# A change to a kernel

A Trainium2 kernel in raw Bass. Each change is traced through the code before it is run; then its result is given, and at the end why.

## The inputs

From the reference program:

~~~python
D_MODEL = 1024
BATCH = 1
SEQ = 512
DEPTH = 2
CHUNK = 64
Q_BLOCK = 128
PLE_DIM = 256
MIX_WIDTH = D_MODEL // 2
POOL_WINDOWS = (2, 4, 8, 16)
POOL_GROUPS = len(POOL_WINDOWS)
POOL_GROUP_DIM = MIX_WIDTH // POOL_GROUPS
CONV_WIDTH = 3
ATTN_HEADS = 4
ATTN_HEAD_DIM = MIX_WIDTH // (2 * ATTN_HEADS)
ATTN_V_DIM = 2 * ATTN_HEAD_DIM
ATTN_QK_WIDTH = ATTN_HEADS * 2 * ATTN_HEAD_DIM
ATTN_V_WIDTH = ATTN_HEADS * ATTN_V_DIM
N_BRANCHES = 3
D_IN = 4 * MIX_WIDTH + 2 * ATTN_QK_WIDTH + ATTN_V_WIDTH + N_BRANCHES * D_MODEL
D_FF = 4 * D_MODEL
EPS = 1e-6
NEG_INF = -1e30
GRID_W = 64
CTX_LEN = 256
N_EVEN = (DEPTH + 1) // 2
N_ODD = DEPTH // 2
N_MOD = 6
D_FF_2 = 4 * D_MODEL
HEAD_DIM = D_MODEL // 16
MLA_HEADS = 8
MLA_NOPE = HEAD_DIM
MLA_ROPE = HEAD_DIM // 2
MLA_V = HEAD_DIM
MLA_Q_LORA = 3 * D_MODEL // 8
MLA_KV_LORA = D_MODEL // 4
GQA_HEADS = 8
GQA_KV_HEADS = 2
GQA_DIM = HEAD_DIM
ATTN_IN = sum(ATTN_PARTS)
MIX_WIDTH_2 = MLA_HEADS * MLA_V + GQA_HEADS * GQA_DIM
def setup_inputs(seed=0):
    out = dict(first_inputs(seed))
    for name, value in second_inputs(seed + 1).items():
        if name != "x":
            out[name + "_2"] = value
    return out
def setup_inputs(seed=0):
    import zlib
    import numpy as np
    out = dict(_drawn_inputs(seed))
    spreads = {}
    factors = {'lam_q1': 4.707,
     'lam_q2': 3.337,
     'norm_ple_g': 3.513,
     'ctx_2': 7.004,
     'norm2_g_2': 8.0,
     'a_q_a_g_2': 8.0,
     'a_w_q_b_2': 5.865,
     'a_kv_a_g_2': 8.0,
     'a_q_norm_g_2': 33.458,
     'a_k_norm_g_2': 32.538,
     'h_f_freq_2': 25.332,
     'final_g_2': 2.736,
     'h_w_in_2': 3.159,
     'h_conv_w_2': 3.365,
     'h_conv_b_2': 8.0,
     'h_f_w1_2': 3.28,
     'h_f_w2_2': 3.31,
     'h_f_b2_2': 3.405,
     'h_f_w3_2': 3.234,
     'h_f_b3_2': 7.055,
     'h_f_w4_2': 3.024,
     'h_skip_2': 8.0,
     'h_w_out_2': 3.19}
    for name, (base, spread) in spreads.items():
        noise = np.random.default_rng([zlib.crc32(name.encode()), seed]).standard_normal(out[name].shape)
        drawn = base * np.exp(spread * noise) if base else spread * noise
        out[name] = jnp.asarray(drawn.astype(out[name].dtype))
    for name, factor in factors.items():
        out[name] = (out[name] * factor).astype(out[name].dtype)
    return out
~~~

## The kernel

This version passes the check below. Parts that the changes do not touch are left out, as marked.

~~~python
import math
from contextlib import ExitStack
import numpy as np
import concourse.bass as bass
from concourse import mybir
F32 = mybir.dt.float32
FR = mybir.dt.float32r
ALU = mybir.AluOpType
ACT = mybir.ActivationFunctionType
AXX = mybir.AxisListType.X
S = 512
D = 1024
NC = 256
EPS = 1e-6
RAWN = 2048
RAWS = 2
PLACES = 3
# ... lines 18 to 35 left out
    for name, l, _, k in param_layout():
# ... lines 37 to 63 left out
def tables():
# ... lines 65 to 73 left out
    M = [np.concatenate([np.full((64, S), x), table(f, 8)], 0) for f, x in ((np.cos, 1.0), (np.sin, 0.0))]
    M = [np.concatenate([m, np.zeros((32, S))], 0) for m in M]
# ... lines 76 to 84 left out
    hi, lo = math.log(1e-2) / 0.3, math.log(1e-2) / 1.5
# ... lines 86 to 100 left out
    parts = [x.reshape(4, 128, 17).transpose(1, 0, 2).reshape(128, 68) for x in (f, fh, f - fh)]
# ... lines 102 to 167 left out
    mlp(3, 1, "mlp_w1_2", "mlp_w2_2")
    return out
SHARED = {name: sem for sem, names in {
# ... lines 171 to 178 stand in the diff
        self.value, self.count, self.owner, self.bank, self.place = {}, {}, {}, {}, {}
        self.counted = False
class Lane:
# ... lines 182 to 187 left out
    def then_inc(self, sem, key, by=1):
        at = SHARED.get(sem, sem)
        if self.eng is None:
            n = self.book.count[at] = self.book.count.get(at, 0) + by
            assert (sem, key) not in self.book.value, (sem, key)
            assert at == sem or self.book.owner.setdefault(at, self.name) == self.name, (sem, key)
            self.book.value[sem, key] = n
        else:
            self.ins.then_inc(self.sems[at], by)
        self.sig = (sem, key)
        return self
    def wait_ge(self, sem, key):
        if self.eng is None:
            return
        n, at = self.book.value[sem, key], SHARED.get(sem, sem)
        if self.held.get(at, 0) < n:
            self.eng.wait_ge(self.sems[at], n)
            self.held[at] = n
    def settle(self):
        if self.sig is None:
            self.steps += 1
            self.then_inc(self.name + "_step", self.steps)
        self.wait_ge(*self.sig)
# ... lines 211 to 214 left out
    def activation(self, out, in_, func, **kw):
        return self.put(self.eng and self.eng.activation(out, in_, func, **kw))
    def tensor_tensor(self, out, a, b, op):
        return self.put(self.eng and self.eng.tensor_tensor(out, a, b, op))
    def tensor_scalar(self, out, a, s1, s2, op0, op1=None):
# ... lines 220 to 238 left out
    def take(self, lane, *freed):
        i = self.n % len(self.places)
        for e in self.free[i]:
            lane.wait_ge(*e)
        self.free[i] = freed
        self.n += 1
        return self.places[i]
def allocate(nc, ctx):
    _, NP = param_columns()
    def sb(name, shape, dt=F32):
        return ctx.enter_context(nc.sbuf_tensor(name, shape, dt))
# ... lines 250 to 255 left out
    for name in ("UH", "UL"):
# ... lines 257 to 260 left out
    FA, FB = twice("FA", "FB", [128, 14336])
    Hs, HB = twice("Hs", "HB", [128, 8, S])
    return dict(
        FA=FA, FB=FB, Hs=Hs, HB=HB, **stream,
        raw=sb("raw", [128, RAWS * RAWN]), wh=sb("wh", [128, PLACES * RAWN], FR),
        wl=sb("wl", [128, PLACES * RAWN], FR),
        RH=sb("RH", [128, 8, S], FR), RL=sb("RL", [128, 8, S], FR),
        SC=sb("SC", [128, 4, 528]), PB=sb("PB", [128, 2304]), PR=sb("PR", [128, NP]),
        CO=sb("CO", [128, sum(CWIDTH)]), ST=sb("ST", [128, 8, 8]), MOD=sb("MOD", [128, 2, 48, 2]),
        RQ=sb("RQ", [128, 36]), MC=sb("MC", [128, 32]), XS=sb("XS", [128, 32]), SH=sb("SH", [128, 8, 2], FR),
        PS=ctx.enter_context(nc.psum_tensor("PS", [128, 8 * 512], F32)))
VM, KG, GV, GQ, KM, QM, PT, TM = 0, 3072, 4608, 5376, 7424, 8960, 9984, 13056
TG = QM
# ... lines 274 to 279 stand in the diff
FILL_AT = {n: i for i, n in enumerate([n for n in range(16) if n % 4][:11])}
BLOCKS2 = [(h + x, q) for h in range(0, 16, 2) for q in range(4) for x in range(2)]
STEPS = [(0, 0), (0, 1), (1, 0), (1, 1)]
CHUNKS2 = [(s, 2, q, j) for q in range(4) for s in ("up", "dn") for j in range(4)]
# ... lines 284 to 287 left out
    return ("b_ev", (i, 1)) if BLOCKS2[i][0] >= 8 and i % 2 else ("b_ed", i)
MODS_AT = [{c: i for i, c in enumerate((3, 4, 5, 6, 7, 12, 13, 14) + tuple(range(15, 31)))}, {4 + i: i for i in range(24)}]
HIDDEN_AT = {1 + 2 * n: n for n in range(3)}
# ... lines 291 to 296 stand in the diff
    at, _ = param_columns()
    Hs, UH, UL, raw, wh, wl, RH, RL, FA, SC, PB, PR, CO, ST, MOD, MC, XS, SH, PS = (bufs[n] for n in (
        "Hs", "UH", "UL", "raw", "wh", "wl", "RH", "RL", "FA", "SC", "PB", "PR", "CO", "ST", "MOD", "MC", "XS", "SH", "PS"))
    FB, HB, RQ, UHP, ULP = bufs["FB"], bufs["HB"], bufs["RQ"], bufs["UHP"], bufs["ULP"]
    wall = aps["wall"]
    book = Book()
    index = {x[0]: i for i, x in enumerate(plan)}
    halves_of = [i for i, x in enumerate(plan) if x[4]]
    ring = [i for i in halves_of if plan[i][4] is True]
    place = {i: s for s, i in enumerate(ring)}
    def before(i):
        return place[i] if i in place else place[next(x for x in ring if x > i)]
    co, o = {}, 0
    for n, w in zip(CONSTS, CWIDTH):
# ... lines 311 to 316 left out
    def ps(key, n=512, p=128, o=0):
        b = book.bank[key] if book.counted else 0
        return PS[0:p, 512 * b + o:512 * b + o + n]
# ... lines 320 to 322 left out
    def fa(o, n, p=128):
        return FA[0:p, o:o + n]
    def fat(o, k, n=512):
        return FA[:, o + k * n:o + (k + 1) * n]
    def sc(i, a=16, b=528, p=128):
        return SC[0:p, i, a:b]
# ... lines 329 to 340 left out
    def whole(tag):
        i = index[tag]
        return raw[0:plan[i][2], (i % RAWS) * RAWN:(i % RAWS) * RAWN + plan[i][3]]
    def pair(tag, o, n=128):
        if tag == ("cs",):
            return FB[:, CS + o:CS + o + n], FB[:, CS + 2048 + o:CS + 2048 + o + n]
        if tag == ("ct",):
            return HB[:, o:o + n], HB[:, 2048 + o:2048 + o + n]
        i = index[tag]
        a = (place[i] % PLACES) * RAWN + o
        return (wh[0:plan[i][2], a:a + n], wl[0:plan[i][2], a:a + n])
# ... lines 352 to 360 left out
    def hid(M, k):
        return R(k) if M == 3 else U(k)
# ... lines 363 to 375 left out
        return fa(KM, 512) if n in (2, 5) else SSQ
# ... lines 377 to 405 left out
    X_LAST = {1: ("ao", 0, 7), 2: ("up", 0, 3, 7), 3: ("dn", 0, 3, 7), 4: ("ao", 1, 7), 5: ("up", 1, 3, 7),
              6: ("gv", 0), 7: ("gv", 1), 8: ("up", 2, 3, 7), 9: ("iv", 3, 1, 3)}
# ... lines 408 to 418 left out
    FIRST = {0: ("qk", 0, 0), 1: ("up", 0, 0, 0), 3: ("qk", 1, 0), 4: ("up", 1, 0, 0), 7: ("up", 2, 0, 0), 8: ("hw", 0), 9: ("up", 3, 0, 0)}
    def queries(h):
        x = 512 * (h % 2)
        return ULP[0:96, 2048 + x:2560 + x] if h // 2 % 2 else FA[0:96, QM + x:QM + x + 512]
# ... lines 423 to 428 stand in the diff
        return lambda k: MOD[:, M - 2, 40 + k, 0:1]
    def tensor_program(p):
        spare = list(range(8))
        freed = {b: () for b in range(8)}
        def take(key, *frees, of=range(8), held=False):
            b = next(x for x in spare if x in of)
            spare.remove(b)
            if not held:
                spare.append(b)
            for e in freed[b]:
                p.wait_ge(*e)
            freed[b] = frees
            book.bank[key] = b
            return b
        def release(*keys):
            for key in keys:
                spare.append(book.bank[key])
        def three(out, pair_w, pair_x, start, stop):
            (a, b), (x, y) = pair_w, pair_x
            p.matmul(out, a, x, start, False)
            p.matmul(out, a, y, False, False)
            return p.matmul(out, b, x, False, stop)
        def group(key, out, items):
            n = len(items)
            for i, (w, x, made) in enumerate(items):
                for e in made:
                    p.wait_ge(*e)
                three(out, w, x, i == 0, i == n - 1)
            p.then_inc("sum", key)
        def from_x(tag, keys, frees, n, of=range(8), by_tile=False):
# ... lines 459 to 519 left out
        def square_sums(n):
            take(("ms", n), ("rs", n) if n < 10 else ("ms", n))
            out = ps(("ms", n))
            if n in WHOLE:
                p.wait_ge("ssq", (n, 7))
# ... lines 525 to 528 left out
            p.wait_ge("ssq", (n, 6))
# ... lines 530 to 535 left out
        def last_sums(tiles):
# ... lines 537 to 539 left out
            if first:
                p.wait_ge("ssq", (10, 6))
# ... lines 542 to 558 left out
        def filters(c):
            if c in HIDDEN_AT:
# ... lines 561 to 567 left out
                else:
                    p.wait_ge("w23", 0)
                    p.wait_ge("hid", n - 1)
# ... lines 571 to 573 left out
            if c in SPECTRA_AT:
# ... lines 575 to 577 left out
                for f in range(2):
                    for x in range(2):
                        key = ("fs", s, f, x, par)
                        if t4 % 2 == 0:
                            take(key, ("fs_k" if par else "fs_c", (s, f, x)), held=True)
                        p.wait_ge("f_lo", (s, x, t4))
                        three(ps(key), pair(("cs",), 1024 * x + 256 * t4 + 128 * f), taps(x), t4 % 2 == 0, t4 % 2 == 1)
# ... lines 585 to 594 left out
            if c in TAPS_AT:
# ... lines 596 to 598 left out
                for d in range(2):
                    key = ("ft", s, t4, d)
                    take(key, ("f_tap", (s, t4, d)))
# ... lines 602 to 610 stand in the diff
                    if first:
                        first_x(("up", M, q, j), keys, frees, n)
                    else:
                        from_x(("up", M, q, j), keys, frees, n, by_tile=n in (7, 9) and q == 0 and j == 1)
                    if M == 2:
                        filters(8 * q + j)
                for j in range(4):
                    tag = ("dn", M, q, j)
                    p.wait_ge("w_lo", tag)
                    for m in range(2):
                        key = ("dn", M, q, 2 * j + m)
                        take(key, ("h_dn", (M, q, 2 * j + m)))
                        if (M, q, j, m) == (3, 3, 3, 1):
                            for k in range(8):
                                p.wait_ge("r_lo", (M, q, k))
                                three(ps(key), pair(tag, 256 * k + 128 * m), hid(M, k), k == 0, k == 7)
# ... lines 627 to 629 left out
                            continue
                        group(key, ps(key), [(pair(tag, 256 * k + 128 * m), hid(M, k), [("r_lo", (M, q, k))]) for k in range(8)])
                    if M == 2:
                        filters(8 * q + 4 + j)
        def layer(l):
# ... lines 635 to 682 left out
            p.wait_ge("raw%d" % (index["pw", l] % RAWS), ("pw", l))
            for i in range(4):
# ... lines 685 to 687 left out
                p.matmul(ps(key), whole(("pw", l))[:, 128 * i:128 * i + 128], fat(LM, i), True, True).then_inc("sum", key)
# ... lines 689 to 724 left out
            def fill(f, head=None):
# ... lines 726 to 747 left out
                for m in range(2):
                    key = ("bo", l, br, 2 * j + m)
                    take(key, ("bo_v", (l, br, 2 * j + m)), of=range(7))
                    part = "ya" if br == 0 else "yb"
# ... lines 752 to 815 left out
            group(key + (0,), ps(key + (0,), NC), [(pair(tag, stride * k + o), C(k), [("c_lo", k)]) for k in range(8)])
# ... lines 817 to 827 left out
        def second_attention():
# ... lines 829 to 924 left out
                        group(key, ps(key, w), [(pair(tag, 288 + 128 * k), pairf(768 * k + o, w), [("kv_lo", (i, k))]) for k in range(2)])
# ... lines 926 to 928 left out
                    group(key, ps(key, 512, 96), [(pair(tag, 96 * k, 96), pairf(1536 + 512 * k, 512), [("cq_lo", k)]) for k in range(3)])
# ... lines 930 to 954 left out
            def b_scores(*blocks):
# ... lines 956 to 967 left out
                def part(i, o, w):
                    qa, ka, _, _ = operands(i)
                    b = 1024 * (i % 2)
                    p.matmul(PS[:, b + o:b + o + w], qa, ka[:, o:o + w], True, True)
                    if o:
                        p.then_inc("sum", ("bs", i))
                    elif early_max(i):
                        p.then_inc("sum", ("bh", i))
# ... lines 976 to 1048 left out
        def hyena():
            low, high = range(4), range(4, 8)
            def chunk(j):
                tag = ("hw", j)
                keys = [tag + (m,) for m in range(2)]
# ... lines 1054 to 1080 left out
            def inverse(s, f, of=low):
                p.wait_ge("w_lo", ("ct",))
                for k in range(4):
                    key = ("ib", s, f, k)
                    take(key, ("iv_s", (s, f, k)), of=of)
                    for par in range(2):
                        for x in range(2):
                            p.wait_ge("y_lo" if par == 0 else "y_lo_g", (s, f, x))
# ... lines 1089 to 1092 left out
            def out_part(j, ks):
                p.wait_ge("w_lo", ("ho", j))
                for m in range(2):
# ... lines 1096 to 1098 left out
                    for k in ks:
                        p.wait_ge("ym_lo", k)
# ... lines 1101 to 1165 left out
    def scalar_program(a):
        done = [0]
        two = Turns([0, 1])
        def w_hi(tag, ahead=1):
            while done[0] < len(halves_of) and before(halves_of[done[0]]) <= place[index[tag]] + ahead:
                i = halves_of[done[0]]
                t = plan[i][0]
                a.wait_ge("raw%d" % (i % RAWS), t)
                if t == ("cs",):
                    a.wait_ge("sum", ("bv", 63))
                elif t == ("ct",):
                    a.wait_ge("spill", 0)
# ... lines 1178 to 1185 stand in the diff
            else:
                a.wait_ge("sum", X_LAST[n] if n != 3 or k < 4 else ("pr", 0, 7))
            if n == 7:
# ... lines 1189 to 1191 left out
            a.activation(X(n, k)[0], Hs[:, k, :], ACT.Copy, scale=gain(n, k)).then_inc("e_hi", (n, k))
        def stream(n, k):
# ... lines 1194 to 1196 left out
            if k == 0:
# ... lines 1198 to 1207 left out
                a.activation(SSQ, Hs[:, 0, :], ACT.Square).then_inc("h_sq", (n, 0))
                return
            freed = ("ssq", (n, k)) if k < 7 or n in WHOLE else ("sum", ("ms", n))
            s = book.place["sq", n, k] = two.take(a, freed)
            a.activation(sc(s), Hs[:, k, :], ACT.Square).then_inc("h_sq", (n, k))
# ... lines 1213 to 1217 left out
        def norm_hi(n, second=None, shift=None):
            for k in range(8):
# ... lines 1220 to 1226 left out
                else:
                    a.wait_ge("sum", {0: ("qk", 0, 3), 3: ("qk", 1, 3), 7: ("up", 2, 0, 1), 8: ("hw", 0, 1), 9: ("up", 3, 0, 1)}[n])
                if shift is None:
                    a.activation(X(n, k)[0], scr(("u", n, k)), ACT.Copy).then_inc("u_hi", (n, k))
# ... lines 1231 to 1244 left out
        def filters(c):
            if c in HIDDEN_AT:
# ... lines 1247 to 1252 left out
                a.activation(y, y, ACT.Sin).then_inc("hid", n)
                if n == 2:
                    a.settle()
                    a.activation(FB[:, HID:HID + 512], y, ACT.Copy).then_inc("hid_hi", 0)
            if c in SPECTRA_AT:
                s, t4 = SPECTRA_AT[c]
                if t4 == 1:
                    a.wait_ge("sum", ("fs", s, 1))
                    for f in range(2):
                        if s:
                            a.wait_ge("k_out%d" % f, s - 1)
                        for x in range(2):
                            a.activation(spectrum(f, x)[0], ps(("fs", s, f, x, 0)), ACT.Copy).then_inc("fs_c", (s, f, x))
# ... lines 1266 to 1270 left out
            if c in TAPS_AT:
                s, t4 = TAPS_AT[c]
                before = (s, t4 - 1) if t4 else (s - 1, 3)
                a.wait_ge("f_tap", (s, t4, 1))
                if before[0] < 0:
                    a.wait_ge("r_lo", (2, 0, 1))
                else:
                    a.wait_ge("f_ssq", before)
                    a.wait_ge("sum", ("fs",) + before)
                if t4 == 0 and s:
                    a.wait_ge("sum", ("fn", s - 1))
                a.activation(sc(2) if t4 else FQ, fa(QR, 512), ACT.Square)
                a.activation(sc(3), fa(QR + 512, 512), ACT.Square).then_inc("f_sq", (s, t4))
                if t4 == 0:
                    a.wait_ge("f_qr", s)
                for x in range(2):
                    a.activation(taps(x)[0], fa(QR + 512 * x, 512), ACT.Copy).then_inc("f_hi", (s, x, t4))
# ... lines 1288 to 1294 stand in the diff
                            x = scr(("relu", M, q, k))
                            a.activation(x, x, ACT.Square).then_inc("r_sq", (M, q, k))
                            a.settle()
                        else:
                            if q == 0 and j == 0:
# ... lines 1300 to 1302 left out
                                a.activation(x, x, ACT.Relu, bias=ST[:, 5, k:k + 1]).then_inc("r_relu", (M, q, k))
                            else:
                                a.wait_ge("sum", ("up", M, q, k))
                                s = book.place["relu", M, q, k] = two.take(a, ("r_lo", (M, q, k)))
                                x = sc(s)
                                a.activation(x, ps(("up", M, q, k)), ACT.Relu).then_inc("r_relu", (M, q, k))
                            a.wait_ge("r_sq", (M, q, k))
                        if q:
                            a.wait_ge("sum", ("dn", M, q - 1, 7))
                        else:
                            a.wait_ge("sum", (("wo", 0, 7), ("wo", 1, 7), ("aw", 7), ("ho", 7))[M])
                        a.activation(hid(M, k)[0], x, ACT.Copy).then_inc("r_hi", (M, q, k))
                    if M == 2:
                        filters(8 * q + j)
                    if M < 2 and q == 0 and j == 0:
                        for v in range(2 - M):
# ... lines 1319 to 1324 stand in the diff
                    if M == 2:
                        filters(8 * q + 4 + j)
        def layer(l):
# ... lines 1328 to 1331 left out
            hn = Turns([0, 1, 2, 3], ("u_lo", (n, 6)), ("u_lo_g", (n, 7)))
# ... lines 1333 to 1335 left out
            for k in range(8):
# ... lines 1337 to 1340 left out
                a.activation(sc(s), fat(LQ if k < 4 else LK, k % 4), ACT.Square).then_inc("hn_sq", (l, k))
# ... lines 1342 to 1350 left out
            for t in range(4):
                a.wait_ge("sum", ("v", l, 1, t))
                a.activation(fa(LV + 512 * t, 512), ps(("v", l, t)), ACT.Copy).then_inc("v", (l, t))
            for j in range(2):
                w_hi(("pa", l, j))
                for k in (2 * j, 2 * j + 1):
# ... lines 1357 to 1359 left out
                    a.activation(fat(LM, k), ps(("pa", l, k)), ACT.Copy).then_inc("pa_o", (l, k))
            for j in range(2):
                w_hi(("cx", l, j))
                for k in (2 * j, 2 * j + 1):
                    a.wait_ge("sum", ("cx", l, k))
                    a.activation(fat(LG, k), ps(("cx", l, k)), ACT.Copy).then_inc("cx", (l, k))
            for j in range(2):
                w_hi(("cc", l, j))
            for k in range(4):
# ... lines 1369 to 1371 left out
                a.activation(RH[:, k, :], scr(("ya", l, k)), ACT.Copy).then_inc("part_hi", ("ya", l, k))
# ... lines 1373 to 1389 left out
                    a.activation(PB[:, b:b + nk], ps(("sc", l, i, x), nk), ACT.Exp, bias=st[:, 1:2], scale=RQ[:, c:c + 1],
                                 accum_out=st[:, 2:3]).then_inc("p_exp", (l, i, x))
            def turn(i):
# ... lines 1393 to 1395 left out
                a.activation(sc(s, 16, 16 + nk), ps(("tr", l, i), nk), ACT.Copy).then_inc("p_t", (l, i))
            def out_square(h):
                a.wait_ge("o_x", (l, h))
                s = book.place["osq", l, h] = att.take(a, ("o_n", (l, h)))
                a.activation(sc(s), fat(LQ, h), ACT.Square).then_inc("o_sq", (l, h))
# ... lines 1401 to 1403 left out
            def yc_high(h):
                a.wait_ge("o_n", (l, h))
                a.wait_ge("sum", ("bo", l, 0, 7))
                a.activation(RH[:, h, :], fat(LQ, h), ACT.Copy).then_inc("yc_hi", (l, h))
# ... lines 1408 to 1645 left out
        def om_hi(i):
# ... lines 1647 to 1653 left out
        def hyena():
# ... lines 1655 to 1685 left out
            def signal(s):
                for t4 in range(4):
                    a.wait_ge("sum", ("sg", s, t4))
                    a.wait_ge("sum", ("sv", s - 1, 1, 3) if s else ("dn", 2, 3, 7))
                    a.activation(UH[:, t4, :], ps(("sg", s, t4)), ACT.Copy).then_inc("sg_hi", (s, t4))
            def skip(s):
                od, hf = STEPS[s]
                a.wait_ge("sum", ("sg", s, 3))
                for i in range(4):
                    k = 4 * hf + i
                    a.activation(fat(VV, k), fat(VV, k), ACT.Copy, scale=col("h_skip_2", 0, 8 * od + k)).then_inc("xs", (s, i))
            def butterfly(s, f):
                for x in range(2):
# ... lines 1699 to 1701 left out
                    a.activation(T[x], ps(("sv", s, f, 2 * x)), ACT.Copy).then_inc("bf_c", (s, f, x))
            def products(s, f):
                a.wait_ge("sum", ("iv", s - 1 + f, 1 - f, 3) if (s, f) != (0, 0) else ("dn", 2, 3, 7))
                for i, (e, x) in enumerate((("p_even", Z[1]), ("p_even", Z[3]), ("p_odd", Z[0]), ("p_odd", T[0]))):
                    a.wait_ge(e, (s, f, i % 2))
                    a.activation(UH[:, 4 + i, :], x, ACT.Copy).then_inc("y_hi", (s, f, i))
            def mixed(hf):
                for k in range(4 * hf, 4 * hf + 4):
                    a.wait_ge("vx", (2 + hf, k % 4))
                    a.wait_ge("sum", ("hw", 11, 1))
                    a.activation(RH[:, k, :], fat(VV, k), ACT.Copy).then_inc("ym_hi", k)
# ... lines 1713 to 1762 left out
        w_hi(("up", 2, 0, 0))
        norm_root(7)
        norm_hi(7, ("up", 2, 0, 1), lambda k: MOD[:, 0, 24 + k, 0:1])
# ... lines 1766 to 1770 left out
        w_hi(("up", 3, 0, 0))
        norm_root(9)
        norm_hi(9, ("up", 3, 0, 1), lambda k: MOD[:, 1, 24 + k, 0:1])
        mlp(3, 9)
        norm_root(10)
        for k in (6, 7):
            a.wait_ge(*h_made(10, k))
            a.activation(Hs[:, k, :], Hs[:, k, :], ACT.Copy, scale=col("final_g_2", None, k)).then_inc("fin_g", k)
        a.wait_ge("sum", ("rsb", 10, 1))
        a.activation(SSQ, ps(("rsb", 10, 1)), ACT.Copy).then_inc("fin_r", 0)
    def vector_program(v):
        done = [0]
        pairs = Turns([2, 3])
        def w_lo(tag, ahead=1):
            while done[0] < len(halves_of) and before(halves_of[done[0]]) <= place[index[tag]] + ahead:
                i = halves_of[done[0]]
# ... lines 1787 to 1794 stand in the diff
                v.tensor_scalar(ST[:, 4, 0:4], ps(("ms", n, 0), 4), 1.0 / D, EPS, MUL, ADD)
                v.settle()
                v.wait_ge("sum", ("ms", n))
# ... lines 1798 to 1810 left out
            if n in (2, 5):
                for k in range(2):
                    h, lo = proj(512 * k, 512)
                    v.wait_ge("pp_hi", (n // 3, k))
                    v.tensor_tensor(lo, fa(512 * k, 512), h.bitcast(F32), SUB).then_inc("pp_lo", (n // 3, k))
# ... lines 1816 to 1819 left out
        def projection_low(l, j):
            h, lo = proj(1024, 1024)
            v.wait_ge("pj_hi", (l, j))
            v.tensor_tensor(lo, whole(("pj", l, j)), h.bitcast(F32), SUB).then_inc("pj_lo", (l, j))
        def early_low(n, k):
            v.wait_ge("e_hi", (n, k))
            h, lo = X(n, k)
            v.stt(lo, Hs[:, k, :], gain(n, k), h.bitcast(F32), MUL, SUB).then_inc("e_lo", (n, k))
# ... lines 1828 to 1844 left out
        def norm_low(n, k, shift=None):
            h, lo = X(n, k)
            v.wait_ge("u_hi", (n, k))
            if shift is None:
                v.tensor_tensor(lo, scr(("u", n, k)), h.bitcast(F32), SUB).then_inc("u_lo", (n, k))
            else:
                v.stt(lo, scr(("u", n, k)), shift(k), h.bitcast(F32), ADD, SUB).then_inc("u_lo", (n, k))
        def norm(n):
            rstd_h(n)
            shift = None
            if n >= 6:
                _, l, sec = mod_norm(n)
# ... lines 1857 to 1885 left out
        def phase(n):
# ... lines 1887 to 1890 left out
            v.wait_ge("sum", ("hid", n))
            v.tensor_scalar(y, ps(("hid", n), 512, r), col("h_f_b%d_2" % (n + 1), 0, 0, r), col("h_f_freq_2", 0, n, r),
                            ADD, MUL).then_inc("hid_y", n)
# ... lines 1894 to 1902 left out
            if n == 2:
                v.memset(FB[64:128, HID + 512:HID + 1024].bitcast(F32), 0.0)
                v.wait_ge("hid_hi", 0)
                v.tensor_tensor(FB[0:64, HID + 512:HID + 1024], y[0:64], FB[0:64, HID:HID + 512].bitcast(F32), SUB).then_inc("hid_lo", 0)
# ... lines 1907 to 1922 left out
        def filters(c):
# ... lines 1924 to 1928 left out
            if c in SPECTRA_AT and SPECTRA_AT[c][1] == 3:
                s = SPECTRA_AT[c][0]
                v.wait_ge("sum", ("fs", s, 3))
                for f in range(2):
                    for x in range(2):
                        (ka, kb), odd = spectrum(f, x), ps(("fs", s, f, x, 1))
                        v.wait_ge("fs_c", (s, f, x))
# ... lines 1936 to 1962 left out
        def mlp(M, n):
            gate = gate_of(M)
# ... lines 1965 to 1970 stand in the diff
                            v.wait_ge("sum", ("up", M, q, k))
                            if M < 2:
                                v.wait_ge("rs", n)
                                v.stt(sc(s), ps(("up", M, q, k)), 0.0, rstd(n), MAX, MUL).then_inc("r_x", (M, q, k))
                            else:
                                v.tensor_tensor(sc(s), ps(("up", M, q, k)), rstd(n), MUL).then_inc("r_x", (M, q, k))
                        x = scr(("relu", M, q, k))
                        if M >= 2:
                            v.wait_ge("r_relu", (M, q, k))
                            y = x if q == 0 and j == 0 else ps(("up", M, q, k))
                            v.tensor_tensor(x, y, x, MUL).then_inc("r_sq", (M, q, k))
                        v.wait_ge("r_hi", (M, q, k))
                        h, lo = hid(M, k)
                        v.tensor_tensor(lo, x, h.bitcast(F32), SUB).then_inc("r_lo", (M, q, k))
# ... lines 1985 to 1993 left out
                        modulation(M, MODS_AT[M][c])
                if M == 2 and q == 3:
# ... lines 1996 to 2001 stand in the diff
                            v.wait_ge("h_dn", (M, q - 1, k))
                        add_h("h_dn", (M, q, k), ps(("dn", M, q, k)), k, gate(k) if gate else None)
# ... lines 2004 to 2012 left out
        def layer(l):
# ... lines 2014 to 2083 left out
            for j in range(2):
                w_lo(("cc", l, j))
                for k in (2 * j, 2 * j + 1):
# ... lines 2087 to 2096 left out
                    v.stt(y, sc(x), col("conv_w", l, 8 + k), y, MUL, ADD).then_inc("cv", (l, k))
# ... lines 2098 to 2270 left out
        def context_low():
            for k in range(8):
                h, lo = C(k)
                v.wait_ge("c_hi", k)
                v.stt(lo, fa(PT + NC * k, NC), MOD[:, 0, k, 1:2], h.bitcast(F32), ADD, SUB).then_inc("c_lo", k)
        def second_attention():
# ... lines 2277 to 2281 left out
            def latent(m):
# ... lines 2283 to 2291 left out
                for i in range(2):
                    h, lo = pairf(768 * i + o, w)
# ... lines 2294 to 2310 left out
            def cq_low(m):
                h, lo = pairf(1536 + 512 * m, 512)
# ... lines 2313 to 2403 left out
            def weights(i):
                st, x = ST[:, i % 4, :], PB[:, 768 * (i % 3):768 * (i % 3) + 768]
                v.wait_ge("b_exp", i)
                v.reciprocal(st[:, 3:4], st[:, 2:3])
                v.settle()
                v.tensor_scalar(x, x, st[:, 3:4], None, MUL).then_inc("b_p", i)
# ... lines 2410 to 2451 left out
        def hyena():
# ... lines 2453 to 2479 left out
            def products(s, f):
                even0, odd0, even1, odd1 = (ps(("sv", s, f, i)) for i in range(4))
                k0, k1, k2, k3 = (fat(XX, i) for i in range(4))
                before = (s - 1 + f, 1 - f)
# ... lines 2484 to 2521 left out
                    v.tensor_tensor(UL[:, t, :], Z[1 + 2 * i], UH[:, t, :].bitcast(F32), SUB).then_inc("y_lo", (s, f, i))
# ... lines 2523 to 2542 left out
                v.tensor_tensor(RL[:, k, :], fat(VV, k), RH[:, k, :].bitcast(F32), SUB).then_inc("ym_lo", k)
# ... lines 2544 to 2612 left out
    def gpsimd_program(g):
        def square_sum(n):
            for k in range(1, 8 if n in WHOLE else 7):
# ... lines 2616 to 2618 left out
                g.tensor_tensor(SSQ, SSQ, scr(("sq", n, k)), ADD).then_inc("ssq", (n, k))
        def norm_low(n):
            for k in (1, 3, 5, 7):
                g.wait_ge("u_hi", (n, k))
                g.tensor_tensor(UL[:, k, :], scr(("u", n, k)), UH[:, k, :].bitcast(F32), SUB).then_inc("u_lo_g", (n, k))
        def om_low(k):
            g.wait_ge("om_hi", k)
            g.tensor_tensor(UL[:, k, :], sc(2 + k % 2), UH[:, k, :].bitcast(F32), SUB).then_inc("om_lo_g", k)
# ... lines 2627 to 2677 left out
        def filters(s, t4):
            for x in range(2):
                h, lo = taps(x)
                g.wait_ge("f_hi", (s, x, t4))
                g.tensor_tensor(lo, fa(QR + 512 * x, 512), h.bitcast(F32), SUB).then_inc("f_lo", (s, x, t4))
# ... lines 2683 to 2686 left out
                g.settle()
            g.tensor_tensor(FQ, FQ, sc(3), ADD).then_inc("f_ssq", (s, t4))
        def products(s, f):
# ... lines 2690 to 2695 stand in the diff
                g.wait_ge("bo_v", (l, 1, k))
                g.tensor_tensor(fat(LM, k), fat(LM, k), scr(("gate", l, 1, k)), ADD).then_inc("mg", (l, k))
            square_sum(3 * l + 1)
# ... lines 2699 to 2709 left out
                filters(s, t4)
        square_sum(8)
        for s in range(4):
# ... lines 2713 to 2718 stand in the diff
            g.wait_ge("fin_g", k)
            g.tensor_tensor(Hs[:, k, :], Hs[:, k, :], SSQ, MUL).then_inc("out_g", k)
    def sync_program(s):
        where = {}
        for M in range(2):
            for c, i in MODS_AT[M].items():
                q, j = divmod(c + 1, 8)
                where[("up", M, q, j) if j < 4 else ("dn", M, q, j - 4)] = (M, i)
        def weights(r):
            tag, _, p, n, _, _ = plan[r]
            if r == 1:
                s.wait_ge("ld_x3", 0)
            if r >= RAWS:
# ... lines 2732 to 2737 stand in the diff
                "raw%d" % (r % RAWS), tag, 16)
        def modulation(l, i):
# ... lines 2740 to 2750 left out
        def filter_loads(c):
            if c == 1:
                s.wait_ge("sum", ("bt", 63, 1))
                s.dma_start(PB[0:64, 1536:1728], aps["w23"]).then_inc("w23", 0, 16)
            if c in WEIGHTS_AT:
# ... lines 2756 to 2758 left out
                else:
                    s.wait_ge("sum", ("hid", 0))
# ... lines 2761 to 2824 left out
    block = ctx.enter_context(nc.Block())
    @block.sync
    def _(eng):
        sync_program(Lane("sp", book, eng, sems))
    @block.tensor
    def _(eng):
        tensor_program(Lane("pe", book, eng, sems))
    @block.scalar
    def _(eng):
        scalar_program(Lane("act", book, eng, sems))
    @block.vector
    def _(eng):
        vector_program(Lane("dve", book, eng, sems))
    @block.gpsimd
    def _(eng):
        gpsimd_program(Lane("pool", book, eng, sems))
def kernel(**inputs):
# ... lines 2842 to 2847 left out
    def tiles(a):
        return a.reshape(-1, 128).T
# ... lines 2850 to 2882 left out
    plan = loads()
    offset, n = [], 0
    for _, _, p, w, _, _ in plan:
# ... lines 2886 to 2888 left out
    for off, (_, pieces, p, w, _, _) in zip(offset, plan):
# ... lines 2890 to 2911 left out
~~~

## The check

Each version is built for the chip and then run in the instruction-level simulator with its race detector on. The run must end, and the outputs must be finite and agree with the reference within bounds. A version can fail by a data race, a semaphore race, a deadlock, NaN or inf, wrong values, a read of memory that it has not written, or a refusal by the build. The simulator fills memory that was never written with NaN and refuses most reads of bytes that still belong to an earlier tile.

## Change 1, to the kernel above

~~~diff
--- before.py
+++ after.py
@@ -171,8 +171,11 @@
     "squares": ("hn_sq", "o_sq", "j_sq", "h_sq", "c_sq"),
     "roots": ("hn_rt", "o_rt", "j_rt", "rt"),
     "means": ("hn_ms", "o_ms", "j_ms", "ms"),
-    "highs": ("c_hi", "kv_hi", "cq_hi", "om_hi", "ym_hi", "sg_hi", "y_hi"),
-    "lows": ("c_lo", "kv_lo", "cq_lo", "ym_lo", "sg_lo", "y_lo"),
+    "highs": ("c_hi", "kv_hi", "cq_hi", "om_hi", "ym_hi", "sg_hi", "y_hi", "s_hi", "t_hi"),
+    "lows": ("c_lo", "kv_lo", "cq_lo", "ym_lo", "sg_lo", "y_lo", "s_lo", "t_lo"),
+    "sums": ("ssq", "s_sum", "t_sum"),
+    "parts": ("cv", "mix"),
+    "copies": ("fs_c", "r_11", "m1_c"),
 }.items() for name in names}
 class Book:
     def __init__(self):
@@ -274,6 +277,7 @@
 LQ, LK, LV, LM, LG = 0, 2048, 4096, 6144, 10240
 SB, JUNK, MB = 1024, 3072, 4096
 X1, CS, VV, XX = 0, 4096, 8192, 12288
+TT, SS, BB = 0, 6144, 10240
 TAPS, HID, W4S, KS, QR, W4, TAP1, FEAT = 0, 2048, 3072, 8192, 12288, 13312, 14080, 8192
 MUL, ADD, SUB, MAX = ALU.mult, ALU.add, ALU.subtract, ALU.max
 BLOCKS1 = [(h, q) for h in range(4) for q in range(4)]
@@ -291,6 +295,7 @@
 TAPS_AT = {6 + 5 * s + t4: (s, t4) for s in range(4) for t4 in range(4)}
 SPECTRA_AT = {7 + 5 * s + t4: (s, t4) for s in range(4) for t4 in range(4)}
 WEIGHTS_AT = {5 + 5 * s: s for s in range(4)}
+SPLIT = {("up", 3, 1 + i // 4, i % 4): i for i in range(12)}
 def halves_ahead(part, M, q, j):
     return 2 if (part, M, q, j) in (("up", 3, 0, 1), ("up", 2, 0, 1), ("up", 2, 0, 2), ("dn", 1, 3, 1)) else 1
 def build(nc, aps, bufs, ctx, plan, offset):
@@ -423,6 +428,26 @@
     def keys(h, p0=0, p1=96):
         x = 768 * (h % 2)
         return UHP[p0:p1, 2048 + x:2816 + x] if h // 2 % 2 else FA[p0:p1, KM + x:KM + x + 768]
+    def weight_sums(tag, i, n=512):
+        o = SS + 4096 * (SPLIT[tag] % 2) + 512 * i
+        return FB[:, o + 2048:o + 2048 + n], FB[:, o:o + n]
+    def weight_sums32(tag, i, n=512):
+        o = SS + 4096 * (SPLIT[tag] % 2) + 512 * i
+        return fa(o, n)
+    def tile_sums(i):
+        if i == 1:
+            return UH[:, 0:4, 256:512], UL[:, 0:4, 256:512]
+        o = TT + 2048 * (i - 2)
+        return tuple(FB[:, a:a + 1024].rearrange("p (k c) -> p k c", c=256) for a in (o, o + 1024))
+    def tile_sums32(i):
+        x = PB[:, 0:1024] if i == 1 else fa(TT + 2048 * (i - 2) + 1024, 1024)
+        return x.rearrange("p (k c) -> p k c", c=256)
+    def block_parts(x, tag):
+        w = x.rearrange("p (k m c) -> p k m c", m=2, c=128)
+        return w[:, :, 0, :], w[:, 4:8, 1, :]
+    def following(tag):
+        i = index[tag] + 1
+        return plan[i][0] if i < len(plan) and plan[i][0] in SPLIT else None
     def gate_of(M):
         if M < 2:
             return None
@@ -602,9 +627,51 @@
                     w = FB[:, W4S + 512 * d:W4S + 512 * d + 512]
                     p.matmul(ps(key), FB[:, HID + 128 * t4:HID + 128 * t4 + 128], w, True, False)
                     p.matmul(ps(key), FB[:, HID + 512 + 128 * t4:HID + 640 + 128 * t4], w, False, True).then_inc("sum", key)
+        def seven(tag):
+            _, _, q, j = tag
+            keys = [("s7", q, j, r) for r in range(4)]
+            for r, e in enumerate((("r_11", (q, j)), ("mix", (q, j, 0)), ("mix", (q, j, 3)), ("mix", (q, j, 4)))):
+                take(keys[r], e)
+            def block(r, left, right, start):
+                for k in range(4):
+                    three(ps(keys[r], NC), left(k), right(k), start and k == 0, k == 3)
+            def weights(m, kh):
+                return lambda k: pair(tag, 256 * (4 * kh + k) + 128 * m)
+            def sums(i):
+                return lambda k: tuple(x[:, 128 * k:128 * k + 128] for x in weight_sums(tag, i - 1))
+            def tiles(kh, th):
+                return lambda k: tuple(x[:, 4 * kh + k, NC * th:NC * th + NC] for x in (UH, UL))
+            def tsums(i):
+                return lambda k: tuple(x[:, k, :] for x in tile_sums(i))
+            p.wait_ge("w_lo", tag)
+            block(0, weights(0, 0), tiles(0, 0), True)
+            p.then_inc("sum", keys[0])
+            p.wait_ge("s_lo", (tag, 0))
+            p.wait_ge("t_lo", 2)
+            block(1, sums(2), tsums(2), True)
+            p.then_inc("sum", keys[1])
+            p.wait_ge("s_lo", (tag, 1))
+            p.wait_ge("t_lo", 3)
+            block(2, sums(3), tsums(3), True)
+            p.then_inc("sum", keys[2])
+            p.wait_ge("t_lo", 1)
+            block(3, sums(1), tsums(1), True)
+            p.then_inc("sum", keys[3])
+            p.wait_ge("mix", (q, j, 1))
+            p.wait_ge("t_lo", 4)
+            block(2, weights(1, 1), tsums(4), False)
+            p.then_inc("sum", keys[2] + (1,))
+            p.wait_ge("mix", (q, j, 2))
+            block(3, sums(4), tiles(1, 1), False)
+            p.then_inc("sum", keys[3] + (1,))
+            block(0, weights(0, 1), tiles(1, 0), False)
+            p.then_inc("sum", tag[:3] + (2 * j + 1,))
         def mlp(M, n):
             for q in range(4):
                 for j in range(4):
+                    if ("up", M, q, j) in SPLIT:
+                        seven(("up", M, q, j))
+                        continue
                     ks, first = (2 * j, 2 * j + 1), q == 0 and j == 0
                     keys = [("up", M, q, k) for k in ks]
                     frees = [[("r_x" if M < 2 or first else "r_sq", (M, q, k))] for k in ks]
@@ -1178,8 +1245,51 @@
                     a.wait_ge("u_w", (8, 7))
                 elif place[i] >= PLACES:
                     a.wait_ge(*plan[ring[place[i] - PLACES]][5])
-                a.activation(pair(t, 0, plan[i][3])[0], whole(t), ACT.Copy).then_inc("w_hi", t)
+                if t in SPLIT:
+                    for x, y in zip(block_parts(pair(t, 0, plan[i][3])[0], t), block_parts(whole(t), t)):
+                        a.activation(x, y, ACT.Copy)
+                    a.then_inc("w_hi", t)
+                else:
+                    a.activation(pair(t, 0, plan[i][3])[0], whole(t), ACT.Copy).then_inc("w_hi", t)
                 done[0] += 1
+        def sums_hi(tag):
+            if tag is None:
+                return
+            a.wait_ge("s_sum", tag)
+            for x in range(2):
+                a.activation(weight_sums(tag, 2 * x, 1024)[0], weight_sums32(tag, 2 * x, 1024), ACT.Copy).then_inc("s_hi", (tag, x))
+        def tiles_hi(i):
+            a.wait_ge("t_sum", i)
+            if i == 1:
+                a.wait_ge("sum", ("up", 3, 0, 7))
+            a.activation(tile_sums(i)[0], tile_sums32(i), ACT.Copy).then_inc("t_hi", i)
+        def first_copy(tag):
+            _, M, q, j = tag
+            a.wait_ge("sum", ("s7", q, j, 0))
+            if (q, j) > (1, 1):
+                a.wait_ge("mix", (q, j - 2, 4) if j > 1 else (q - 1, j + 2, 4))
+            else:
+                a.wait_ge("r_lo", (M, 0, 7))
+            a.activation(sc(2 + j % 2, 16, 272), ps(("s7", q, j, 0), NC), ACT.Copy).then_inc("m1_c", (q, j))
+        def combined(tag):
+            _, M, q, j = tag
+            x0, x1 = sc(0), sc(1)
+            a.wait_ge("mix", (q, j, 3))
+            a.activation(x1, x1, ACT.Relu)
+            a.settle()
+            a.activation(x1, x1, ACT.Square)
+            a.settle()
+            a.wait_ge("sum", ("dn", M, q - 1, 7))
+            a.activation(hid(M, 2 * j + 1)[0], x1, ACT.Copy).then_inc("r_hi", (M, q, 2 * j + 1))
+            a.wait_ge("mix", (q, j, 4))
+            a.activation(sc(0, 272, 528), sc(0, 272, 528), ACT.Relu)
+            a.wait_ge("sum", ("up", M, q, 2 * j + 1))
+            a.wait_ge("r_lo", (M, q, 2 * j - 2) if j else (M, q - 1, 6))
+            a.activation(sc(0, 16, 272), ps(("s7", q, j, 0), NC), ACT.Relu).then_inc("r_11", (q, j))
+            a.settle()
+            a.activation(x0, x0, ACT.Square)
+            a.settle()
+            a.activation(hid(M, 2 * j)[0], x0, ACT.Copy).then_inc("r_hi", (M, q, 2 * j))
         def early_hi(n, k):
             if n == 0:
                 a.wait_ge("ld_par", 0)
@@ -1288,7 +1398,13 @@
         def mlp(M, n):
             for q in range(4):
                 for j in range(4):
+                    if ("up", M, q, j) in SPLIT:
+                        first_copy(("up", M, q, j))
                     w_hi(("up", M, q, j), halves_ahead("up", M, q, j))
+                    sums_hi(following(("up", M, q, j)))
+                    if ("up", M, q, j) in SPLIT:
+                        combined(("up", M, q, j))
+                        continue
                     for k in (2 * j, 2 * j + 1):
                         if M < 2:
                             a.wait_ge("r_x", (M, q, k))
@@ -1319,6 +1435,9 @@
                             silu(M, v)
                 for j in range(4):
                     w_hi(("dn", M, q, j), halves_ahead("dn", M, q, j))
+                    if M == 3 and q == 0:
+                        tiles_hi((3, 2, 4, 1)[j])
+                    sums_hi(following(("dn", M, q, j)))
                     if q == 3:
                         for k in (2 * j, 2 * j + 1):
                             stream(n + 1, k)
@@ -1787,8 +1906,48 @@
                 t = plan[i][0]
                 h, lo = pair(t, 0, plan[i][3])
                 v.wait_ge("w_hi", t)
-                v.tensor_tensor(lo, whole(t), h.bitcast(F32), SUB).then_inc("w_lo", t)
+                if t in SPLIT:
+                    for x, y, z in zip(block_parts(lo, t), block_parts(whole(t), t), block_parts(h.bitcast(F32), t)):
+                        v.tensor_tensor(x, y, z, SUB)
+                    v.then_inc("w_lo", t)
+                else:
+                    v.tensor_tensor(lo, whole(t), h.bitcast(F32), SUB).then_inc("w_lo", t)
                 done[0] += 1
+        def sums_lo(tag, x):
+            if tag is None:
+                return
+            h, lo = weight_sums(tag, 2 * x, 1024)
+            v.wait_ge("s_hi", (tag, x))
+            v.tensor_tensor(lo, weight_sums32(tag, 2 * x, 1024), h.bitcast(F32), SUB).then_inc("s_lo", (tag, x))
+        def tiles_lo(i):
+            h, lo = tile_sums(i)
+            v.wait_ge("t_hi", i)
+            v.wait_ge("t_sum", {3: 2, 2: 4}.get(i, i))
+            v.tensor_tensor(lo, tile_sums32(i), h.bitcast(F32), SUB).then_inc("t_lo", i)
+        def combined(tag):
+            _, M, q, j = tag
+            u2, u3 = sc(2 + j % 2, 16, 272), sc(2 + j % 2, 272, 528)
+            m6, m7, m5 = (ps(("s7", q, j, r), NC) for r in range(1, 4))
+            v.wait_ge("sum", ("s7", q, j, 1))
+            v.wait_ge("m1_c", (q, j))
+            v.tensor_tensor(u2, u2, m6, ADD).then_inc("mix", (q, j, 0))
+            v.wait_ge("sum", ("s7", q, j, 2))
+            v.settle()
+            v.tensor_tensor(u3, u2, m7, ADD).then_inc("mix", (q, j, 1))
+            sums_lo(following(tag), 0)
+            v.wait_ge("sum", ("s7", q, j, 3))
+            v.wait_ge("mix", (q, j, 1))
+            v.tensor_tensor(sc(1, 272, 528), u3, m5, ADD).then_inc("mix", (q, j, 2))
+            sums_lo(following(tag), 1)
+            v.wait_ge("sum", ("s7", q, j, 2, 1))
+            v.tensor_tensor(sc(1, 16, 272), u2, m7, ADD).then_inc("mix", (q, j, 3))
+            v.wait_ge("sum", ("s7", q, j, 3, 1))
+            v.tensor_tensor(sc(0, 272, 528), u2, m5, ADD).then_inc("mix", (q, j, 4))
+            hidden_low(M, q, 2 * j + 1, sc(1))
+        def hidden_low(M, q, k, x):
+            v.wait_ge("r_hi", (M, q, k))
+            h, lo = hid(M, k)
+            v.tensor_tensor(lo, x, h.bitcast(F32), SUB).then_inc("r_lo", (M, q, k))
         def rstd_h(n):
             if n == 10:
                 v.wait_ge("sum", ("ms", n, 0))
@@ -1965,6 +2124,11 @@
             for q in range(4):
                 for j in range(4):
                     w_lo(("up", M, q, j), halves_ahead("up", M, q, j))
+                    if ("up", M, q, j) in SPLIT:
+                        if j:
+                            hidden_low(M, q, 2 * j - 2, sc(0))
+                        combined(("up", M, q, j))
+                        continue
                     for k in (2 * j, 2 * j + 1):
                         if M < 2 or (q == 0 and j == 0):
                             s = book.place["relu", M, q, k] = pairs.take(v, ("r_lo", (M, q, k)))
@@ -1996,6 +2160,12 @@
                     gains(8)
                 for j in range(4):
                     w_lo(("dn", M, q, j), halves_ahead("dn", M, q, j))
+                    if j == 0 and ("up", M, q, 3) in SPLIT:
+                        hidden_low(M, q, 6, sc(0))
+                    if M == 3 and q == 0:
+                        tiles_lo((3, 2, 4, 1)[j])
+                    for x in range(2):
+                        sums_lo(following(("dn", M, q, j)), x)
                     for k in (2 * j, 2 * j + 1):
                         v.wait_ge("sum", ("dn", M, q, k))
                         if q:
@@ -2690,6 +2860,34 @@
             for x in range(2):
                 g.wait_ge("z_m", (s, f, x))
                 g.tensor_tensor(Z[2 * x], Z[2 * x], Z[2 * x + 1], SUB).then_inc("z_r", (s, f, x))
+        def tile_parts():
+            def part(kh, th):
+                return fa(BB + 2048 * kh, 2048).rearrange("p (k c) -> p k c", c=512)[:, :, NC * th:NC * th + NC]
+            g.wait_ge("u_lo", (9, 7))
+            for k in range(8):
+                g.tensor_tensor(fa(BB + 512 * k, 512), UH[:, k, :].bitcast(F32), UL[:, k, :].bitcast(F32), ADD)
+            g.settle()
+            g.tensor_tensor(tile_sums32(3), part(1, 1), part(0, 1), SUB).then_inc("t_sum", 3)
+            g.settle()
+            g.tensor_tensor(tile_sums32(2), tile_sums32(3), part(0, 0), ADD).then_inc("t_sum", 2)
+            g.settle()
+            g.tensor_tensor(tile_sums32(4), part(1, 0), tile_sums32(2), SUB).then_inc("t_sum", 4)
+            g.tensor_tensor(tile_sums32(1), part(0, 1), part(0, 0), SUB).then_inc("t_sum", 1)
+            g.settle()
+        def block_sums(tag):
+            w = whole(tag).rearrange("p (k m c) -> p k m c", m=2, c=128)
+            a11, a12, a21, a22 = (w[:, 4 * kh:4 * kh + 4, m, :] for m in range(2) for kh in range(2))
+            s1, s2, s3, s4 = (weight_sums32(tag, i).rearrange("p (k c) -> p k c", c=128) for i in range(4))
+            i = SPLIT[tag]
+            if i >= 2:
+                g.wait_ge("sum", ("up", 3, 1 + (i - 2) // 4, 2 * ((i - 2) % 4) + 1))
+            g.wait_ge("raw%d" % (index[tag] % RAWS), tag)
+            g.tensor_tensor(s1, a21, a22, ADD)
+            g.tensor_tensor(s3, a11, a21, SUB)
+            g.settle()
+            g.tensor_tensor(s2, s1, a11, SUB)
+            g.settle()
+            g.tensor_tensor(s4, a12, s2, SUB).then_inc("s_sum", tag)
         def layer(l):
             norm_low(3 * l)
             for k in range(8):
@@ -2713,6 +2911,9 @@
             for f in range(2):
                 products(s, f)
         square_sum(9)
+        tile_parts()
+        for tag in SPLIT:
+            block_sums(tag)
         square_sum(10)
         g.wait_ge("fin_r", 0)
         for k in (6, 7):
@@ -2732,6 +2933,8 @@
                 before = plan[r - RAWS]
                 if before[4]:
                     s.wait_ge("w_lo", before[0])
+                    if before[0] in SPLIT:
+                        s.wait_ge("s_sum", before[0])
                 else:
                     s.wait_ge(*before[5])
             s.dma_start(whole(tag), wall[offset[r]:offset[r] + p * n].rearrange("(p n) -> p n", p=p)).then_inc(
~~~

### Trace

1. The diff, hunk by hunk.
- `SHARED`: s_hi/t_hi join "highs", s_lo/t_lo join "lows"; new groups "sums", "parts", "copies".
- `TT, SS, BB = 0, 6144, 10240`: offsets in FA/FB.
- `SPLIT`: ("up",3,q,j), q=1..3, numbered 0..11.
- Helpers: weight sums in two 4096-column slots; tile sums in FA/FB, PB[:,0:1024], UH/UL[:,0:4,256:512].
- PE `seven`: four banks, seven block products.
- ACT: partial w_hi, `sums_hi`, `tiles_hi`, `first_copy`, `combined`; sc(0..3), RH.
- DVE: partial w_lo, `sums_lo`, `tiles_lo`, `combined`, `hidden_low`; RL.
- Pool: `tile_parts`, `block_sums`.
- SP: extra `s_sum` wait before a raw slot is refilled.

2. Semaphores. Does each group keep one owner? ssq, s_sum, t_sum are incremented on Pool; cv, mix on DVE; fs_c, r_11, m1_c on ACT. All new names are grouped, so the count does not grow. The new "sum" keys ("s7",q,j,r), ("s7",q,j,2,1), ("s7",q,j,3,1), ("up",3,q,2j+1) are distinct. The key ("up",3,q,2j) is gone; its printed waiters sit behind `continue`. `plan[..][5]` is left out.

3. Algebra. A = weights (m, kh), B = tiles (kh, th). Pool: s1=A21+A22, s2=s1−A11, s3=A11−A21, s4=A12−s2; t3=B22−B12, t2=t3+B11, t4=B21−t2, t1=B12−B11.
Bank 0 = A11B11, later +A12B21 = C11, into `sc(0,16,272)`.
u2 = A11B11+s2t2. Its terms: s2t2 = (A21+A22−A11)(B22−B12+B11).
C22 = u2+s3t3+s1t1: the A11 terms cancel, A21 keeps B12, A22 keeps B22. It goes to `sc(1,272,528)`.
C21 = u2+s3t3+A22t4: A21 keeps B11, A22 keeps B21. It goes to `sc(1,16,272)`.
C12 = u2+s1t1+s4B22: A11 keeps B12, A12 keeps B22, A21 and A22 cancel. It goes to `sc(0,272,528)`.
sc(0) is row k=2j and sc(1) is k=2j+1, as `hid(M,2*j)` and `hid(M,2*j+1)` take them.

4. Partial wh/wl. `block_parts` writes m=0 for k 0..7 and m=1 for k 4..7. PE reads `weights(0,0)`, `(0,1)`, `(1,1)` only. A21 is read only from raw by Pool, so no unwritten column of wh/wl is read.

5. FA/FB layout. t2 0..2048, t3 2048..4096, t4 4096..6144, slot 0 6144..10240, slot 1 10240..14336, the last column of FA. BB is slot 1: does block 1 clobber it? `tile_parts` ends with `g.settle()` on t_sum 1. The low halves overwrite the fp32 sums in place. Pool reads t3 to make t2 and t2 to make t4; `v.wait_ge("t_sum", {3: 2, 2: 4}.get(i, i))` holds each overwrite back. Names: Pool writes FA, ACT and DVE read FA, and ACT (high) and DVE (low) write FB before PE reads FB behind s_lo/t_lo.

6. Slot reuse. i=2, tag (up,3,1,2), waits sum (up,3,1,1), the last product of i=0. i=4 waits (up,3,1,5), which is i=2. i=11 waits (up,3,3,3), which is i=9. ACT's high write follows `s_sum`. The raw slot is read by Pool too, and SP now waits `s_sum`.

7. UH/UL. `X_LAST[9]` is the inverse that reads UH, and hid(3) is R, so the n=9 input lies in U. Pool reads it after `u_lo (9,7)`, which follows u_hi. t1 overwrites B12: `tiles_hi(1)` waits t_sum 1 and sum (up,3,0,7), the last plain reader. `seven` uses tiles (0,0), (1,0), (1,1), never (0,1). The places of rstd(9), SSQ, Z and T relative to PB[:,0:1024] and FA are left out.

8. PSUM. Four takes on the rotating `spare` list give four different banks. Is a bank accumulated into while being read? Bank 2 is read by mix 1 and PE waits `("mix",(q,j,1))`. Bank 3 is read by mix 2 and PE waits mix 2. Bank 0 is read by m1_c; mix 0 waits m1_c, so the mix 1 wait covers it. The Trainium skill, "PSUM — Partial Sum Buffer", states that last_mm leaves the written bits set and that a synchronised read mid-group is allowed, so `start=False` adds onto the same 256 columns. Frees are r_11, mix 0, mix 3, mix 4, each the last read of its bank. Each DVE add has one PSUM input; Pool has none.

9. SC.
- `first_copy` (1,0), (1,1) wait r_lo (3,0,7), past the old users. (1,2) waits mix (1,0,4); (2,0) waits (1,2,4); (2,1) waits (1,3,4); the slot parity matches each time.
- DVE read-after-write: `v.settle()` guards u2, `wait mix 1` guards u3.
- DVE writes to sc(0), sc(1) come after `hidden_low` of the previous trip, which waited r_hi, and after the settle on mix 0.
- ACT writes `sc(0,16,272)` after r_lo (q,2j−2), or (q−1,6) for j=0, which `hidden_low(M,q,6,…)` supplies. Relu, Square and Copy are separated by settles; the settle on r_11 covers the unsignalled Relu in ACT's FIFO.
- RH writes follow sum (dn,3,q−1,7).
- `stream(10,k)` takes sc(0/1) with stale frees from q=0. It squares Hs after the q=3 dn sum, which needs all eight r_lo (3,3,k), the last readers of sc(0/1). Its wait line is left out.

10. Cycles, by hand.
dn (0,j): tiles_hi 3,2,4,1 need only Pool, which needs u_lo (9,7). At j=3 `ahead=1` yields w_hi/w_lo of (up,1,0), then s_sum, s_hi, s_lo for i=0.
up (1,0): PE takes four banks freed by h_dn of q=0; block 0 needs w_lo only, so m1_c fires. ACT does w_hi (1,1), whose load waits w_lo (dn,0,3), then `sums_hi` i=1, which has no PE wait. DVE mix 0..4 interleave with `sums_lo`, whose s_hi precedes ACT's wait on mix 3.
up (1,1): load (1,2) needs w_lo and s_sum of (1,0), both done; Pool i=2 needs the end of (1,0), which does not depend on this ACT point.
up (1,2): the takes wait r_11 and mix of (1,0), done.
dn (1,0): DVE waits w_hi (dn,1,1) before `hidden_low(6)`. That load needs w_lo and s_sum of (up,1,3), and its ring place is freed by (up,1,2); neither needs r_lo 6.
Last trip: `following` of (up,3,3) is None, and `square_sum(10)` follows block 11, which finishes before any q=3 dn square. No cycle appears.

11. Operands and precision. All new views keep partitions in dim 0 with at most two free dims of small step. The sums are formed in fp32 and split into high and low again, so the extra error is a few fp32 roundings. Nothing new is allocated.

12. Weighing. No fault follows from the printed lines. The riskiest new access is the in-place overwrite of UH/UL[:,0:4,256:512] and of t2/t3, closed by `a.wait_ge("sum", ("up", 3, 0, 7))` and the mapped `t_sum` wait. What remains possible is a clash of Pool's writes to PB or FA with a buffer placed in lines left out, which could show as a data race. The forecast is a pass.

Verdict before the run: it passes the check (chance of passing: 75 in 100).

### Result

The version passed the check. It also gave the right result on a Trainium2 chip.

## Why change 1 passed

A near version failed with a data race:

~~~text
RaceCondition: Single-core race (core 0)
WRITE(FB) without proper synchronization with prior op READ(FA) which is Pool instruction #482, but this WRITE is only synchronized with Pool instructions through #481.
Prior Instruction I-27016 :  PL TensorTensor wait:S[s_sums]>=69 out=[dt.float32@FA_set+1024:[[14336, 128], [1, 1024]]] in=[dt.float32@FA_set+3072:[[14336, 128], [1, 1024]], dt.float32@FA_set+10240:[[14336, 128], [512, 4], [1, 256]]] op=AluOpType.add  update:S[s_sums]++1
[cut]
~~~

From that version to this one:

~~~diff
--- before.py
+++ after.py
@@ -1923,4 +1923,5 @@
             h, lo = tile_sums(i)
             v.wait_ge("t_hi", i)
+            v.wait_ge("t_sum", {3: 2, 2: 4}.get(i, i))
             v.tensor_tensor(lo, tile_sums32(i), h.bitcast(F32), SUB).then_inc("t_lo", i)
         def combined(tag):
~~~

The tightest place is the in-place split of the tile sums. `tile_sums32(3)` is `fa(TT + 2048 + 1024, 1024)`, columns 3072..4096, and the low half of `tile_sums(3)` is the same columns under the name FB. Pool writes t3 and raises `t_sum` 3, then reads t3 again in `g.tensor_tensor(tile_sums32(2), tile_sums32(3), part(0, 0), ADD)`. That matches I-27016 in the message: an add with output FA+1024 and inputs FA+3072 and FA+10240 (`BB`).

In the near version, `tiles_lo(3)` waited only for `t_hi` 3, which follows `t_sum` 3. The FB write was therefore ordered after Pool #481 but not after #482. The message cuts off the writer; it is likely the DVE subtract in `tiles_lo(3)`, since ACT's high write covers 2048..3072 only.

The rule, from the message: a write needs synchronization with another engine's instructions through the last earlier reader of those bytes there. `v.wait_ge("t_sum", {3: 2, 2: 4}.get(i, i))` supplies it. The overwrite of t3 waits for the add that makes t2, and the overwrite of t2 (1024..2048) waits for the subtract that makes t4. The second hazard was not run on its own. t4 has no later Pool reader, and t1's fp32 copy lies in PB while its halves go to UH/UL behind `a.wait_ge("sum", ("up", 3, 0, 7))`.

The trace in hindsight. Step 5 decided it, naming the mapped `t_sum` wait as what holds back the overwrites of t3 and t2.

Step 2's "All new names are grouped, so the count does not grow" holds, but its reason is short: three of the groups are new, and the count is unchanged because ssq, cv and fs_c each give up their own semaphore to one of them. Step 5's "The low halves overwrite the fp32 sums in place" holds for the FA/FB sums that it lists; t1, whose fp32 copy is PB[:,0:1024], is not among them. Step 10's "tiles_hi 3,2,4,1 need only Pool" is false for `tiles_hi(1)`, which also waits for sum (up,3,0,7), as step 7 says; ACT has already waited for that key in up (0,3), so no cycle follows. Step 9's "which `hidden_low(M,q,6,…)` supplies" is false for q=1, where r_lo (3,0,6) comes from the plain path of q=0.

Steps 2, 7, 9 and 10 rested on left-out lines: `plan[..][5]`, X(9) lying in U, `stream`'s wait, ring places. The pass settles the feared PB/FA clash for this run.

To carry over. Where a low half is written over its fp32 source, list every later reader of that source on the producing engine and check that the overwrite waits for the last reader's signal, not for the signal that first announced the data.
